# A change to a kernel

A Trainium2 kernel in raw Bass. Each change is traced through the code before it is run; then its result is given, and at the end why.

## The inputs

From the reference program:

~~~python
D_MODEL = 1024
BATCH = 1
SEQ = 256
DEPTH = 1
CHUNK = 64
Q_BLOCK = 128
SB_HEADS = 8
SB_HEAD_DIM = 64
DA_HEADS = 4
DA_HEAD_DIM = 64
SB_WIDTH = SB_HEADS * SB_HEAD_DIM
DA_WIDTH = DA_HEADS * 2 * DA_HEAD_DIM
IN_WIDTH = 3 * SB_WIDTH + 3 * DA_WIDTH
N_BRANCH = 2
ROPE_THETA = 500000.0
ROPE_DIM = DA_HEAD_DIM // 4
D_FF = ((8 * D_MODEL // 3 + 255) // 256) * 256
EPS = 1e-6
NEG_INF = -1e30
DEPTH_2 = 2
N_A = DEPTH_2 // 2
N_B = DEPTH_2 - N_A
RMS_EPS = 1e-6
FOX_HEADS = 16
FOX_HEAD_DIM = D_MODEL // FOX_HEADS
FOX_WIDTH = FOX_HEADS * FOX_HEAD_DIM
MLA_HEADS = 16
MLA_NOPE = 64
MLA_ROPE = 32
MLA_V = 64
KV_RANK = 4 * MLA_V
Q_RANK = 12 * MLA_V
ROPE_THETA_2 = 10000.0
D_FF_2 = ((8 * D_MODEL // 3 + 255) // 256) * 256
_drawn_inputs = setup_inputs
def setup_inputs(seed=0):
    out = dict(first_inputs(seed))
    for name, value in second_inputs(seed + 1).items():
        if name != "x":
            out[name + "_2"] = value
    return out
def setup_inputs(seed=0):
    import zlib
    import numpy as np
    out = dict(_drawn_inputs(seed))
    spreads = {}
    factors = {'g_q': 4.433,
     'g_k': 5.702,
     'lam_q1': 8.0,
     'lam_k2': 2.751,
     'g_sub': 4.644,
     'b_gate': 8.0,
     'g_ffn': 3.568,
     'attn_norm_2': 6.24,
     'ffn_norm_2': 3.477,
     'kv_norm_2': 8.0,
     'ckv_norm_2': 8.0,
     'cq_norm_2': 8.0,
     'final_norm_2': 2.785}
    for name, (base, spread) in spreads.items():
        noise = np.random.default_rng([zlib.crc32(name.encode()), seed]).standard_normal(out[name].shape)
        drawn = base * np.exp(spread * noise) if base else spread * noise
        out[name] = __import__('jax').numpy.asarray(drawn.astype(out[name].dtype))
    for name, factor in factors.items():
        out[name] = (out[name] * factor).astype(out[name].dtype)
    return out
~~~

## The kernel

This version passes the check below. Parts that the changes do not touch are left out, as marked.

~~~python
from contextlib import ExitStack
import numpy as np
import concourse.bass as bass
from concourse import mybir
P = 128
TOK = 256
D = 1024
NC = D // P
DFF = ((8 * D // 3 + 255) // 256) * 256
NG = DFF // 256
SLAB = 1024
SLOTS = 6
# ... lines 13 to 15 left out
HEADS = 16
# ... lines 17 to 19 left out
SB, DA, GATE, BRANCH, WOUT, FFN1 = 0, 12, 24, 40, 48, 56
FOX = FFN1 + 6 * NG
# ... lines 22 to 28 left out
GAP = UV + 2
# ... lines 30 to 44 left out
C_ID = 0
# ... lines 46 to 49 left out
C_NEG = 640
C_TRIF = 768
C_MCHUNK = 1024
C_MCAUSAL = 1408
C_COS = 1792
C_SIN = 2048
C_COLS = 2304
# ... lines 57 to 63 stand in the diff
MLA_LAST = 14
def trunk(nc, xT_d, slab_d, vec_d, con_d, pos_d, out_d):
    f32, f32r, i32 = mybir.dt.float32, mybir.dt.float32r, mybir.dt.int32
    ALU, ACT = mybir.AluOpType, mybir.ActivationFunctionType
    with ExitStack() as ctx:
        def sb(name, shape, dt=f32):
            return ctx.enter_context(nc.sbuf_tensor(name, shape, dt))
        def sem(name):
            return ctx.enter_context(nc.semaphore(name))
        stage = sb("stage", [P, SLOTS, SLAB])
        w_hi = sb("w_hi", [P, SLOTS, SLAB], f32r)
        w_lo = sb("w_lo", [P, SLOTS, SLAB], f32r)
        xT = sb("xT", [P, NC, TOK])
        a_pair = sb("a_pair", [P, NC, 2 * TOK], f32r)
        a_hi, a_lo = a_pair[:, :, 0:TOK], a_pair[:, :, TOK:2 * TOK]
        arena = sb("arena", [P, 10240])
        arena_r = sb("arena_r", [P, 8192], f32r)
        vec = sb("vec", [P, V_END])
        con = sb("con", [P, C_END])
        rB = sb("rB", [P, TOK])
        rQ = sb("rQ", [P, TOK])
        rKV = sb("rKV", [P, TOK])
        r_col = sb("r_col", [P, 2])
        sq = sb("sq", [P, 2 * TOK])
        pos = sb("pos", [P, TOK], i32)
        o_raw = sb("o_raw", [P, 2, TOK])
        forget = sb("forget", [P, 96])
        sumsq = sb("sumsq", [P, TOK])
        q_cos = sb("q_cos", [P, TOK])
        q_sin = sb("q_sin", [P, TOK])
        soft_s = sb("soft_s", [P, 2, 384])
        soft_p = sb("soft_p", [P, 2, 384])
        soft_t = sb("soft_t", [P, 2, 384])
        tmp = sb("tmp", [P, 6, TOK])
        small = sb("small", [P, 64])
        bank = [ctx.enter_context(nc.psum_tensor(f"bank{i}", [P, 512], f32)) for i in range(8)]
        def span(t, a, n):
            return t[:, a:a + n]
        def chunks(t, a, n):
            return t[:, a:a + n * TOK].rearrange("p (c t) -> p c t", t=TOK)
        sb_q, sb_k = chunks(arena, 0, 4), chunks(arena, 1024, 4)
        sb_v = span(arena, 2048, 1024).rearrange("p (t n) -> p t n", t=2)
        da_q, da_k = chunks(arena, 3072, 4), chunks(arena, 4096, 4)
        da_v = span(arena, 5120, 1024).rearrange("p (t n) -> p t n", t=2)
        gates = chunks(arena, 6144, 16)
        fox_q, fox_k = chunks(arena, 0, 8), chunks(arena, 2048, 8)
        fox_v = span(arena, 4096, 2048).rearrange("p (t n) -> p t n", t=2)
        mla_q, mla_k = chunks(arena, 0, 16), chunks(arena, 4096, 16)
        mla_v = span(arena, 8192, 2048).rearrange("p (t n) -> p t n", t=2)
        eps_v = span(arena, 8192, TOK)
        k_rope = span(arena, 3840, TOK)
        low = chunks(arena, 9216, 4)
        oa_hi, oa_lo = chunks(arena_r, 0, 4), chunks(arena_r, 1024, 4)
        ob_hi, ob_lo = chunks(arena_r, 2048, 4), chunks(arena_r, 3072, 4)
        ff_hi, ff_lo = chunks(arena_r, 0, 2), chunks(arena_r, 512, 2)
# ... lines 119 to 126 stand in the diff
        mo_hi, mo_lo = b_hi, b_lo
        wf = span(vec, V_WF, 128).rearrange("p (k h) -> p k h", h=HEADS)
        wf_split = sb("wf_split", [P, NC, 32], f32r)
        wf_hi, wf_lo = wf_split[:, :, 0:16], wf_split[:, :, 16:32]
        ident = span(con, C_ID, P)
        ones = span(con, C_ONES, P)
        eps = span(con, C_COLS, 1)
# ... lines 134 to 137 left out
        in_x = [sem(f"in_x{i}") for i in range(4)]
        in_vec, in_con, in_pos, out_done = (sem(n) for n in ("in_vec", "in_con", "in_pos", "out_done"))
        loaded = [sem(f"loaded{i}") for i in range(SLOTS)]
        hi_made, lo_made, slab_done = sem("hi_made"), sem("lo_made"), sem("slab_done")
        x_ready, ahi_ready, alo_ready = sem("x_ready"), sem("ahi_ready"), sem("alo_ready")
        bhi_ready, blo_ready = sem("bhi_ready"), sem("blo_ready")
        sum_done, r_ready, col_done, col_ready = sem("sum_done"), sem("r_ready"), sem("col_done"), sem("col_ready")
        qk_taken, v_taken = sem("qk_taken"), sem("v_taken")
        z_done, z_log, z_masked, incl_done, a_exp, a_masked, sbo_done, sbo_hi, sbo_lo = (
            sem(n) for n in ("z_done", "z_log", "z_masked", "incl_done", "a_exp", "a_masked",
                             "sbo_done", "sbo_hi", "sbo_lo"))
        g_taken, g_scaled, g_ready, branch_taken = (sem(n) for n in ("g_taken", "g_scaled", "g_ready", "branch_taken"))
        pair_sq, pair_sum, pair_r, pair_n, pair_ready = (
            sem(n) for n in ("pair_sq", "pair_sum", "pair_r", "pair_n", "pair_ready"))
        rot_done = [sem(f"rot_done{i}") for i in range(2)]
        lam_ready, lamx_ready, lamc_ready = sem("lam_ready"), sem("lamx_ready"), sem("lamc_ready")
        ds_done, ds_taken, ds_exp, dp_ready, dt_done, dt_taken, do_done, do_taken, dms_done, dr_ready, \
            dn_ready, do_hi, do_lo = (
                sem(n) for n in ("ds_done", "ds_taken", "ds_exp", "dp_ready", "dt_done", "dt_taken", "do_done",
                                 "do_taken", "dms_done", "dr_ready", "dn_ready", "do_hi", "do_lo"))
        mix_ready, mhi_ready, mlo_ready = sem("mix_ready"), sem("mhi_ready"), sem("mlo_ready")
        acc_done = sem("acc_done")
# ... lines 160 to 168 stand in the diff
            sem(n) for n in ("epsv_ready", "latms_ready", "lathi_ready", "latlo_ready", "latsum_done", "latr_ready", "latcol_done",
                             "latcol_ready"))
        uq_rotated, uq_nope, uk_taken, uv_taken, rope_ready, krope_ready = (
            sem(n) for n in ("uq_rotated", "uq_nope", "uk_taken", "uv_taken", "rope_ready",
                             "krope_ready"))
        uq_rope = [sem(f"uq_rope{i}") for i in range(8)]
        fin_made = sem("fin_made")
        trig_arg, trig_ready = sem("trig_arg"), sem("trig_ready")
# ... lines 177 to 183 stand in the diff
        def latent(i):
            if i < 6:
                return span(vec, V_CQ + i, 1), cq_hi[:, i, :], cq_lo[:, i, :]
            return span(vec, V_CKV + i - 6, 1), ckv_hi[:, i - 6, :], ckv_lo[:, i - 6, :]
        def lat_bank(i):
            return half((4, 0, 1, 2)[i % 4], 0)
        def gain(m, c):
            return span(vec, V_GAIN + 8 * m + c, 1)
# ... lines 192 to 200 left out
        def soft_bank(g):
            if g < HEADS:
                return bank[4 if g % 2 else 6]
            k = (g - HEADS) // 2
            if g % 2:
                return bank[3 if 2 * k < MLA_ROWS else 4]
            return bank[6]
# ... lines 208 to 212 left out
        def da_pair(p):
            return span(arena, (3072, 4096)[p % 2] + 2 * TOK * (p // 2), 2 * TOK)
# ... lines 215 to 229 left out
        def uq_packed(t, step):
            heads = 4 if step[0] == "R" else 2
# ... lines 232 to 245 left out
        def _(sp):
            for n in range(SLOTS):
                sp.dma_start(stage[:, n, :], slab_d[n]).then_inc(loaded[n], 16)
                if n == 0:
                    sp.dma_start(vec[:, :], vec_d).then_inc(in_vec, 16)
                    for i in range(4):
                        sp.dma_start(xT[:, 2 * i:2 * i + 2, :], xT_d[:, 2 * i:2 * i + 2, :]).then_inc(in_x[i], 16)
                if n == 4:
                    sp.dma_start(con[:, :], con_d).then_inc(in_con, 16)
                    sp.dma_start(pos[:, :], pos_d).then_inc(in_pos, 16)
            def load(n, at):
                m = n - SLOTS
                sp.wait_ge(lo_made, (uq_slab("B" + UQ_STEP[m][1]) if m in UQ_STEP else m) + 1)
                if n == GAP:
                    sp.dma_start(stage[:, n % SLOTS, 0:8], slab_d[at, :, 0:8]).then_inc(loaded[n % SLOTS], 16)
                else:
                    sp.dma_start(stage[:, n % SLOTS, :], slab_d[at]).then_inc(loaded[n % SLOTS], 16)
            def rotary_rows(g):
                sp.wait_ge(uq_rotated, g + 1)
                if g == 3:
                    sp.wait_ge(krope_ready, 16)
                for j in range(4):
                    for rows, t in zip((slice(64, 96), slice(96, 128)), uq_turned(g)):
                        sp.dma_start(mla_q[rows, 4 * g + j, :], t[32 * j:32 * j + 32, :]
                                     ).then_inc(uq_rope[2 * g + j // 2], 16)
            def ffn_loads(base, first=0):
                for n in range(base, base + 5):
                    load(n, n - first)
                with sp.Fori(0, NG - 1) as i:
                    for c, shift in enumerate((1, 1, -2, 0, 0, 0)):
                        n = base + 5 + c
                        sp.wait_ge(lo_made, i * SLOTS + (n + 1 - SLOTS))
                        sp.dma_start(stage[:, n % SLOTS, :],
# ... lines 279 to 281 left out
            def swap_halves(p):
                sp.wait_ge(pair_n, p + 1)
                if p == 0:
                    sp.wait_ge(swap_clear, 1)
                if p >= 2:
                    sp.wait_ge(pair_ready, p - 1)
                x = da_pair(p).rearrange("p (c t) -> p c t", t=TOK)
# ... lines 289 to 294 stand in the diff
                    swap_halves((6, 8, 11, 12).index(n - GATE))
# ... lines 296 to 301 stand in the diff
            for n in range(FFN2 + 6 * NG, FFN3):
                load(n, n + (0 if n < G0 else 4 if n < UK else -3 if n < GAP else -1))
                if n - UQ in (2, 8, 11, 14):
                    rotary_rows((2, 8, 11, 14).index(n - UQ))
            ffn_loads(FFN3, 1)
            for i, (c, count) in enumerate(OUT_PARTS[:-1]):
                sp.wait_ge(out_ready, i + 1)
                sp.dma_start(out_d[:, c:c + count, :], outT[:, c:c + count, :]).then_inc(out_done, 16)
            sp.wait_ge(out_done, 16 * len(OUT_PARTS))
        @block.tensor
        def _(pe):
            def mm(out, lhsT, rhs, start):
                return nc.tensor.matmul(out, lhsT, rhs, start=start, stop=True, skip_group_check=True)
# ... lines 315 to 323 left out
            def first_column_slabs(n, outs, m):
                pe.wait_ge(lo_made, n + len(outs))
                def product(i, k, low):
                    slot, w = (n + i) % SLOTS, slice(k * P, k * P + P)
# ... lines 328 to 340 left out
                for ins in last:
                    ins.then_inc(slab_done, 1)
            def column_slab(n, slot, out, hi=a_hi, lo=a_lo, kv=False):
# ... lines 344 to 348 left out
                last.then_inc(slab_done, 1)
            def row_slab(n, slot, x_hi, x_lo, first, free={}, order=range(NC), between=None):
# ... lines 351 to 357 left out
                last.then_inc(slab_done, 1)
            def last_rows(n, xs, hi_ready, lo_ready, head=4):
# ... lines 360 to 376 left out
                for c in range(head, NC):
                    for j, slot in enumerate((s0, s1)):
                        last = by_weights(slot, c * P, acc(c), *xs[j], False)
                        if c == NC - 1:
                            last.then_inc(slab_done, 1)
# ... lines 382 to 391 left out
            def qkv_slab(J, c, n, m):
# ... lines 393 to 413 left out
                last.then_inc(slab_done, 1)
# ... lines 415 to 450 left out
            def da_norm_sum(p):
# ... lines 452 to 456 left out
                mm(pair_bank(p)[:, :], con[:, C_PAIR:C_PAIR + P], sq[:, :], True).then_inc(pair_sum, 1)
            def da_scores(h):
# ... lines 459 to 461 left out
                for e in range(2):
                    r = slice(64 * e, 64 * e + 64)
# ... lines 464 to 466 left out
            def turn(probs, b):
                for i in range(3):
                    last = nc.tensor.transpose(b[:, i * P:(i + 1) * P], probs[:, i * P:(i + 1) * P], ident)
# ... lines 470 to 480 left out
                else:
                    pe.wait_ge(sbo_lo, 4)
                values(da_v, h, 128, soft_t[:, h % 2, :], half(5, 0)).then_inc(do_done, 1)
            def da_out_sum(h):
                pe.wait_ge(do_taken, h + 1)
                mm(half(1, 0), ones, sq[:, 0:TOK], True).then_inc(dms_done, 1)
# ... lines 487 to 502 stand in the diff
                if k == 0:
                    pe.wait_ge(uk_taken, 1)
                    pe.wait_ge(krope_ready, 16)
                    pe.wait_ge(latcol_ready, 1)
                    pe.wait_ge(uq_nope, 4)
                if k == 4:
                    pe.wait_ge(uk_taken, 2)
                pe.wait_ge(s_taken, HEADS + 2 * k)
                for g in (2 * k, 2 * k + 1):
                    for out, of_q, of_k in TILES:
                        last = mm(soft_bank(HEADS + g)[:, out], mla_q[:, g, of_q], mla_k[:, g, of_k], out.start == 0)
                    last.then_inc(s_done, 1)
# ... lines 515 to 526 left out
            def attend(n):
# ... lines 528 to 532 left out
                if n - 3 in FOX_AT:
                    outputs(FOX_AT[n - 3])
# ... lines 535 to 555 left out
            def wide_slab(n, slot, out):
# ... lines 557 to 561 left out
                last.then_inc(slab_done, 1)
# ... lines 563 to 631 left out
            for s in range(8):
# ... lines 633 to 647 left out
                last.then_inc(slab_done, 1)
                attend(n)
            rows_out(WOUT, lambda c: (b_hi[:, c, :], b_lo[:, c, :]), lambda c: (mhi_ready, c // 2 + 1),
                     lambda c: (mlo_ready, c // 2 + 1), head=2)
            ffn(0, FFN1)
            for J in range(4, 8):
                for c in range(6):
                    n = FOX + 6 * (J - 4) + c
                    qkv_slab(J, c, n, 2)
                    if n == FOX + 1:
                        pe.wait_ge(wf_ready, 1)
# ... lines 659 to 661 left out
                        last.then_inc(f_raw, 1)
                    if n == FOX + 2:
                        norm_sum(2)
                    if n == FOX + 3:
                        norm_cols(rB, r_ready, 3, bank[7][:, 0:2], col_done)
                    if n == FOX + 4:
                        pe.wait_ge(f_turned, 1)
                        for t in range(2):
                            last = nc.tensor.transpose(bank[7][:, 32 * t:32 * t + 32],
                                                       tmp[0:32, 0, t * P:(t + 1) * P], ident[0:32, 0:32])
# ... lines 672 to 683 stand in the diff
            ffn(1, FFN2)
            for i in range(9):
                n = DQ + i
                if i >= 4:
                    pe.wait_ge(latlo_ready, i - 3)
                if i == 0:
# ... lines 690 to 700 left out
            def keys_slab(e):
# ... lines 702 to 711 left out
                last.then_inc(slab_done, 1)
            def values_slab(e):
# ... lines 714 to 723 left out
                last.then_inc(slab_done, e - 1)
            def uq_step(step):
# ... lines 726 to 740 left out
                last.then_inc(slab_done, 1)
# ... lines 742 to 757 left out
            for c in range(NC):
# ... lines 759 to 766 left out
                else:
# ... lines 768 to 772 left out
                    last.then_inc(slab_done, 1)
# ... lines 774 to 784 left out
        def _(act):
# ... lines 786 to 790 left out
            def split_hi(n, slot, turn):
                act.wait_ge(loaded[slot], 16 * (turn + 1))
                nc.scalar.activation(w_hi[:, slot, :], stage[:, slot, :], ACT.Copy).then_inc(hi_made, 1)
            def next_hi(n):
                m = n + SLOTS
                if m < NSLAB:
                    act.wait_ge(slab_done, n + 1)
# ... lines 798 to 804 left out
                    else:
                        cols = (slice(None), m % SLOTS, slice(0, 8 if m == GAP else SLAB))
                        hi, raw = w_hi[cols], stage[cols]
                    nc.scalar.activation(hi, raw, ACT.Copy).then_inc(hi_made, 1)
# ... lines 809 to 837 left out
            def v_out(J, v, n):
                act.wait_ge(slab_done, n + 1)
                act.wait_ge(col_ready, 1 if J < 4 else 2)
                j = J % 2 if J < 4 else J - 4
                for t in range(2):
                    last = nc.scalar.activation(v[:, t, j * TOK:(j + 1) * TOK], half(V_BANK, t), ACT.Copy,
                                                scale=r_col[:, t:t + 1])
                last.then_inc(v_taken, 1)
            def latent_split(i):
                raw, (g, hi, _) = lat_bank(i), latent(i)
                act.wait_ge(slab_done, DQ + i + 1)
# ... lines 849 to 854 left out
                nc.scalar.activation(hi, raw, ACT.Copy, scale=g).then_inc(lathi_ready, 1)
# ... lines 856 to 861 left out
            def sb_high(c):
                for e in range(2):
# ... lines 864 to 866 left out
                    nc.scalar.activation(sp_hi[:, e, 0:384], soft_p[:, e, :], ACT.Copy).then_inc(sp_high, 1)
# ... lines 868 to 871 left out
            def sb_out(c):
                act.wait_ge(sbo_done, 2 * c + 2)
                nc.scalar.activation(oa_hi[:, c, :], half(5, 0), ACT.Copy).then_inc(sbo_hi, 1)
            def da_exp(h):
                act.wait_ge(ds_taken, h + 1)
                for e in range(2):
                    for t, cols in enumerate((slice(0, 128), slice(128, 384))):
                        i = 2 * e + t
                        last = nc.scalar.activation(soft_p[:, e, cols], soft_s[:, e, cols], ACT.Exp, scale=0.125,
                                                    bias=s_neg[:, i:i + 1], accum_out=s_sum[:, i:i + 1])
                last.then_inc(ds_exp, 1)
            def da_turned(h):
                act.wait_ge(dt_done, h + 1)
                nc.scalar.activation(soft_t[:, h % 2, :], bank[0][:, 0:384], ACT.Copy).then_inc(dt_taken, 1)
# ... lines 886 to 889 left out
            def da_out_norm(h):
# ... lines 891 to 893 left out
                inverse_rms(tmp[:, 4, :], half(1, 0), P).then_inc(dr_ready, 1)
            def da_out(h):
                act.wait_ge(dn_ready, h + 1)
                nc.scalar.activation(ob_hi[:, h, :], tmp[:, 5, :], ACT.Copy).then_inc(do_hi, 1)
            def exps(g):
                act.wait_ge(s_taken, g + 1)
                for t, cols in enumerate((slice(0, 128), slice(128, 384))):
                    i = 2 * (g % 2) + t
                    last = nc.scalar.activation(soft_p[:, g % 2, cols], soft_s[:, g % 2, cols], ACT.Exp,
                                                scale=0.125 if g < HEADS else rq_col[:, t:t + 1],
                                                bias=s_neg[:, i:i + 1], accum_out=s_sum[:, i:i + 1])
                last.then_inc(p_exp, 1)
            def turned(g):
                act.wait_ge(t_done, g + 1)
                nc.scalar.activation(soft_t[:, g % 2, :], bank[7][:, 0:384], ACT.Copy).then_inc(t_taken, 1)
            def out_hi(k):
                act.wait_ge(o_done, 2 * k + 2)
                nc.scalar.activation((fo_hi if k < 8 else mo_hi)[:, k % 8, :], half(5, 0), ACT.Copy).then_inc(o_hi, 1)
# ... lines 912 to 949 left out
            def silu(q, p, scaled, count):
                act.wait_ge(scaled, count)
                nc.scalar.activation(tmp[:, 2 + p, :], tmp[:, p, :], ACT.Silu).then_inc(silu_ready, 1)
            def ff_high(q, p):
                act.wait_ge(ff_made, q + 1)
                nc.scalar.activation(ff_hi[:, p, :], tmp[:, 4 + p, :], ACT.Copy).then_inc(ffhi_ready, 1)
            def low_out(n, i):
                act.wait_ge(slab_done, n + 1)
                nc.scalar.activation(low[:, i, :], half(4 + (0, 2, 1, 3)[i], 1), ACT.Copy).then_inc(low_taken, 1)
            def ffn_first(f, base):
                q = 22 * f
                for c in range(5):
                    n = base + c
                    if c == 1:
                        norm_end(2 * f + 1)
                        nc.scalar.preload_act_table_set("silu_and_others")
                        if f == 0:
                            act.wait_ge(trig_arg, 1)
                            nc.scalar.activation(q_cos[:, :], soft_s[:, 0, 0:TOK], ACT.Sin).then_inc(trig_ready, 1)
                            nc.scalar.activation(q_sin[:, :], soft_s[:, 1, 0:TOK], ACT.Sin).then_inc(trig_ready, 1)
# ... lines 970 to 978 left out
                    act.wait_ge(slab_done, n + 1)
                    split_hi(n + SLOTS, n % SLOTS, n // SLOTS + 1)
            def ffn_round(f, base, i, last=False):
                for c in range(5 if last else 6):
# ... lines 983 to 993 left out
                    if not last or n + SLOTS < NSLAB:
                        act.wait_ge(slab_done, n + 1)
# ... lines 996 to 1009 left out
            for c in range(NC):
                if c % 2 == 0:
                    act.wait_ge(in_x[c // 2], 16)
                nc.scalar.activation(a_hi[:, c, :], xT[:, c, :], ACT.Copy, scale=gain(0, c)).then_inc(ahi_ready, 1)
# ... lines 1014 to 1016 left out
            nc.scalar.activation(wf_hi, wf, ACT.Copy).then_inc(wfhi_ready, 1)
# ... lines 1018 to 1024 left out
            def pair_factor(p):
# ... lines 1026 to 1028 left out
                inverse_rms(tmp[:, 4:6, :].rearrange("p c t -> p (c t)"), pair_bank(p)[:, :], 64).then_inc(pair_r, 1)
# ... lines 1030 to 1032 left out
            for n in range(DA, GATE):
# ... lines 1034 to 1040 left out
                if n == DA:
                    nc.scalar.activation(tri, con[:, C_TRI:C_TRI + 2 * P], ACT.Copy).then_inc(tri_made, 1)
# ... lines 1043 to 1050 left out
            def gates_out(c):
# ... lines 1052 to 1054 left out
                nc.scalar.activation(x, x, ACT.Exp, scale=-1.0).then_inc(g_ready, 2)
# ... lines 1056 to 1068 left out
            for s in range(8):
# ... lines 1070 to 1072 left out
                if side:
                    act.wait_ge(mix_ready, j + 1)
                    nc.scalar.activation(b_hi[:, 2 * j:2 * j + 2, :], gates[:, 2 * j:2 * j + 2, :], ACT.Copy
                                         ).then_inc(mhi_ready, 1)
            rows_out(WOUT)
            after_rows(WOUT, 1)
# ... lines 1079 to 1083 left out
            for n in range(FOX, FOXO):
                if n == FOX + 2:
                    norm_end(2)
                if n == FOX + 5:
                    act.wait_ge(f_abs, 1)
                    log1p_exp(forget[:, 32:64]).then_inc(f_log, 1)
                if (n - FOX) % 6 == 5:
                    v_out(4 + (n - FOX) // 6, fox_v, n)
# ... lines 1092 to 1101 stand in the diff
            ffn(1, FFN2)
            norm_start(4)
            next_hi(after_ffn[1])
            next_hi(after_ffn[1] + 1)
            for i in range(9):
                n = DQ + i
                if i < 4:
                    for c in (2 * i, 2 * i + 1):
                        nc.scalar.activation(b_hi[:, c, :], xT[:, c, :], ACT.Copy, scale=gain(7, c)
# ... lines 1111 to 1121 left out
            def rope_keys():
                act.wait_ge(rope_ready, 2)
                nc.scalar.dma_start(mla_k[64:128, :, :],
                                    k_rope[64:128, :].unsqueeze(1).to_broadcast([64, HEADS, TOK])
                                    ).then_inc(krope_ready, 16)
            def values_out(e):
                act.wait_ge(slab_done, UV + e - 1)
                act.wait_ge(latcol_ready, 1)
                for t in range(2):
                    last = nc.scalar.activation(mla_v[:, t, 512 * (e - 2):512 * (e - 1)],
                                                bank[kv_banks(e)[t]][:, :], ACT.Copy, scale=r_col[:, t:t + 1])
                last.then_inc(uv_taken, 1)
            def uq_nope_out(step):
                pair = 2 * int(step[1]) + (step[0] == "B")
                act.wait_ge(slab_done, uq_slab(step) + 1)
# ... lines 1137 to 1161 left out
            for c in range(NC):
                act.wait_ge(x_ready, 8 * 5 + c + 1)
                nc.scalar.activation(squared[:, c, :], xT[:, c, :], ACT.Square).then_inc(fin_squared, 1)
                for i in {5: (0,), 7: (6, 7)}.get(c, ()):
                    nc.scalar.activation(gained[:, i, :], xT[:, i, :], ACT.Copy, scale=gain(6, i)).then_inc(fin_made, 1)
# ... lines 1167 to 1171 left out
        def _(dve):
# ... lines 1173 to 1181 left out
            def minus_hi(out, a, hi):
                return nc.vector.tensor_tensor(out, a, hi.bitcast(f32), ALU.subtract)
            def split_lo(n, slot):
                dve.wait_ge(hi_made, n + 1)
                minus_hi(w_lo[:, slot, :], stage[:, slot, :], w_hi[:, slot, :]).then_inc(lo_made, 1)
            def next_lo(n):
                m = n + SLOTS - LAG
                if m < NSLAB:
# ... lines 1190 to 1193 left out
                    else:
                        cols = (slice(None), m % SLOTS, slice(0, 8 if m == GAP else SLAB))
                        parts = w_lo[cols], stage[cols], w_hi[cols]
                    minus_hi(*parts).then_inc(lo_made, 1)
            def scaled_lo(out, x, g, hi):
                return nc.vector.scalar_tensor_tensor(out, x, g, hi.bitcast(f32), ALU.mult, ALU.subtract)
            def acc_ready(m, c, last_slab):
                if c < NC - 2:
                    dve.wait_ge(acc_done, 3 * (m - 1) + c // 2 + 1)
                else:
                    dve.wait_ge(slab_done, last_slab + 1)
            def residual(m, c, last_slab):
                acc_ready(m, c, last_slab)
                nc.vector.tensor_tensor(xT[:, c, :], xT[:, c, :], acc(c), ALU.add).then_inc(x_ready, 1)
# ... lines 1208 to 1220 left out
            def qk_out(J, c, n):
                q, k = ((sb_q, sb_k), (da_q, da_k), (fox_q, fox_k), (fox_q, fox_k))[J // 2]
# ... lines 1223 to 1225 left out
                dve.wait_ge(slab_done, n + 1)
# ... lines 1227 to 1232 left out
            def sb_softplus(c):
                for e in range(2):
                    dve.wait_ge(z_log, 2 * c + e + 1)
                    chain(nc.vector.scalar_tensor_tensor(soft_p[:, e, :], bank[6 + e][:, 0:384], 0.0,
                                                         soft_s[:, e, :], ALU.max, ALU.add))
                    own = soft_p[:, e, :].rearrange("p (b t) -> p b t", t=P)[:, 0:3:2, :]
                    below = con[:, C_TRI:C_TRI + P].unsqueeze(1).to_broadcast([P, 2, P])
                    nc.vector.scalar_tensor_tensor(own, below, 1.0, own, ALU.add, ALU.mult).then_inc(z_masked, 1)
                for e in range(2):
                    dve.wait_ge(sp_high, 2 * c + e + 1)
                    minus_hi(sp_lo[:, e, 0:384], soft_p[:, e, :], sp_hi[:, e, 0:384]).then_inc(sp_low, 1)
            def sb_out(c):
                dve.wait_ge(sbo_hi, c + 1)
# ... lines 1246 to 1252 stand in the diff
                dve.wait_ge(ds_done, h + 1)
                if h:
# ... lines 1255 to 1261 stand in the diff
                dve.wait_ge(ds_exp, h + 1)
                chain(nc.vector.reciprocal(s_inv[:, 0:4], s_sum[:, 0:4]))
                nc.vector.tensor_scalar(s_inv[:, 4:6], s_inv[:, 2:4], neg_lam, None, ALU.mult)
                for t, cols in enumerate(TILES):
                    last = nc.vector.tensor_scalar(soft_p[:, 0, cols], soft_p[:, 0, cols], s_inv[:, t:t + 1], None,
                                                   ALU.mult)
                chain(last)
                for t, cols in enumerate(TILES):
                    last = nc.vector.scalar_tensor_tensor(soft_p[:, 0, cols], soft_p[:, 1, cols],
                                                          s_inv[:, 4 + t:5 + t], soft_p[:, 0, cols], ALU.mult,
                                                          ALU.add)
                last.then_inc(dp_ready, 1)
            def da_out(h):
                dve.wait_ge(dr_ready, h + 1)
                if h:
                    dve.wait_ge(do_lo, h)
                nc.vector.scalar_tensor_tensor(tmp[:, 5, :], o_raw[:, h % 2, :], g_sub, tmp[:, 4, :], ALU.mult, ALU.mult
                                               ).then_inc(dn_ready, 1)
            def da_out_low(h):
                dve.wait_ge(do_hi, h + 1)
                minus_hi(ob_lo[:, h, :], tmp[:, 5, :], ob_hi[:, h, :]).then_inc(do_lo, 1)
            def maxima(g):
# ... lines 1284 to 1292 stand in the diff
                                            ).then_inc(s_taken, 1)
                else:
                    times(s_neg[:, i:i + 2], s_max[:, i:i + 2], rq_neg).then_inc(s_taken, 1)
            def probs(g):
                i = 2 * (g % 2)
                dve.wait_ge(p_exp, g + 1)
                chain(nc.vector.reciprocal(s_inv[:, i:i + 2], s_sum[:, i:i + 2]))
                for t, cols in enumerate(TILES):
                    last = nc.vector.tensor_scalar(soft_p[:, g % 2, cols], soft_p[:, g % 2, cols],
                                                   s_inv[:, i + t:i + t + 1], None, ALU.mult)
                last.then_inc(p_ready, 1)
            def out_low(k):
                hi, lo = (fo_hi, fo_lo) if k < 8 else (mo_hi, mo_lo)
                dve.wait_ge(o_hi, k + 1)
                minus_hi(lo[:, k % 8, :], half(5, 0), hi[:, k % 8, :]).then_inc(o_lo, 1)
            def attend_first(n):
# ... lines 1309 to 1311 left out
                if n - 2 in FOX_AT:
                    probs(2 * FOX_AT[n - 2] + 1)
                if n - 1 in FOX_AT:
                    probs(2 * FOX_AT[n - 1])
            def attend(n):
# ... lines 1317 to 1319 left out
                if n - 3 in FOX_AT:
                    out_low(FOX_AT[n - 3])
                if n in FOX_AT:
                    maxima(2 * FOX_AT[n])
                    maxima(2 * FOX_AT[n] + 1)
# ... lines 1325 to 1350 left out
            def gate(q, p, lows):
                both_halves(tmp[:, p, :], 4 + 2 * p, p, lows + 1).then_inc(gu_taken, 1)
                dve.wait_ge(gu_taken, q + 1)
                times(tmp[:, p, :], tmp[:, p, :], rB[:, :]).then_inc(gu_scaled, 1)
            def plain_gate(n, q):
                dve.wait_ge(slab_done, n + 1)
                times(tmp[:, 0, :], half(4, 0), rB[:, :]).then_inc(gu_taken, 1)
            def silu_out(q, p):
                dve.wait_ge(silu_ready, q + 1)
                times(tmp[:, p, :], tmp[:, 2 + p, :], rB[:, :]).then_inc(silu_scaled, 1)
            def up(q, p, lows, ups):
                both_halves(tmp[:, 4 + p, :], 5 + 2 * p, 2 + p, lows + 2).then_inc(up_taken, 1)
                dve.wait_ge(up_taken, ups + 1)
                dve.wait_ge(silu_scaled, q + 1)
                times(tmp[:, 4 + p, :], tmp[:, 4 + p, :], tmp[:, p, :]).then_inc(ff_made, 1)
            def plain_up(n, q, p):
                dve.wait_ge(slab_done, n + 1)
# ... lines 1368 to 1370 left out
            def ff_low(q, p):
                dve.wait_ge(ffhi_ready, q + 1)
                minus_hi(ff_lo[:, p, :], tmp[:, 4 + p, :], ff_hi[:, p, :]).then_inc(fflo_ready, 1)
# ... lines 1374 to 1438 left out
            dve.wait_ge(wfhi_ready, 1)
            minus_hi(wf_lo, wf, wf_hi).then_inc(wf_ready, 1)
            sign, sine = small[:, 6:7], con[:, C_SIN:C_SIN + TOK]
            nc.vector.tensor_tensor_reduce(out=tmp[:, 4, 0:P], in0=con[:, C_ROT:C_ROT + P], in1=con[:, C_NEG:C_NEG + P],
                                           scale=1.0, scalar=0.0, op0=ALU.mult, op1=ALU.add, accum_out=sign
# ... lines 1444 to 1452 left out
            def rotated_pair(p):
# ... lines 1454 to 1459 left out
                nc.vector.tensor_tensor(x, x, r, ALU.add).then_inc(pair_ready, 1)
# ... lines 1461 to 1474 left out
            for c in range(16):
# ... lines 1476 to 1484 left out
                dve.wait_ge(slab_done, n + 1)
# ... lines 1486 to 1494 left out
            for s in range(8):
# ... lines 1496 to 1502 left out
                dve.wait_ge(slab_done, n + 1)
# ... lines 1504 to 1522 left out
            nc.vector.tensor_scalar(cos_arg, cos_arg, 1.5707964, None, ALU.add)
            nc.vector.tensor_scalar(arg, ang, 3.1415925, -3.1415925, ALU.min, ALU.max).then_inc(trig_arg, 1)
            rows_out(WOUT)
            after_rows(WOUT, 1)
            ffn(0, FFN1)
            for n in range(FOX, FOXO):
                attend_first(n)
                J, c = 4 + (n - FOX) // 6, (n - FOX) % 6
                if n == FOX + 1:
                    dve.wait_ge(trig_ready, 2)
                if n == FOX + 3:
                    for i in range(3):
                        qk_out(4, i, FOX + i)
                if n == FOX + 4:
                    dve.wait_ge(f_raw, 1)
                    column(2, bank[7][:, 0:2])
                    times(tmp[0:32, 0, :], bank[7][0:32, TOK:2 * TOK], rB[0:32, :]).then_inc(f_turned, 1)
                if n == FOX + 5:
                    dve.wait_ge(f_done, 1)
                    for part in range(2):
                        for t in range(2):
                            out = forget[:, 16 * t:16 * t + 16]
                            last = nc.vector.tensor_tensor(
                                out, bank[7][:, 32 * t + 16 * part:32 * t + 16 * part + 16],
                                out if part else span(vec, V_BF, 16), ALU.add)
                        chain(last)
                    minus_abs(forget[:, 32:64], forget[:, 0:32]).then_inc(f_abs, 1)
                next_lo(n)
                if n == FOX + 5:
                    dve.wait_ge(f_log, 1)
                    nc.vector.scalar_tensor_tensor(forget[:, 64:96], forget[:, 0:32], 0.0, forget[:, 32:64],
# ... lines 1554 to 1564 stand in the diff
            ffn(1, FFN2)
            def key_value_low(c):
                dve.wait_ge(bhi_ready, c + 1)
                scaled_lo(b_lo[:, c, :], xT[:, c, :], gain(7, c), b_hi[:, c, :]).then_inc(blo_ready, 1)
            def mean_square(out, count):
                nc.vector.scalar_tensor_tensor(out, half(7, 0), 1.0 / count, eps_v, ALU.mult, ALU.add
                                               ).then_inc(latms_ready, 1)
            for i in range(9):
# ... lines 1573 to 1576 left out
                if i == 2:
                    dve.wait_ge(sum_done, 5)
                    nc.vector.tensor_scalar(eps_v, half(7, 0), EPS / D, EPS * EPS, ALU.mult, ALU.add
# ... lines 1580 to 1588 left out
                if i == 8:
                    b = lat_bank(8)
                    dve.wait_ge(slab_done, n + 1)
                    dve.wait_ge(r_ready, 5)
                    own, other, sign = b[64:96, :], b[96:128, :], con[96:128, C_COLS + 2:C_COLS + 3]
                    for r, of, at, op in ((slice(64, 96), q_cos, q_sin, ALU.add), (slice(96, 128), q_sin, q_cos, ALU.subtract)):
                        times(k_rope[r, :], own, of[64:96, :])
                        chain(nc.vector.scalar_tensor_tensor(tmp[r, 0, :], other, sign, at[96:128, :], ALU.mult, ALU.mult))
                        chain(nc.vector.tensor_tensor(k_rope[r, :], k_rope[r, :], tmp[r, 0, :], op))
                        times(k_rope[r, :], k_rope[r, :], rB[r, :]).then_inc(rope_ready, 1)
            def keys_out(e):
                dve.wait_ge(latr_ready, 2)
                dve.wait_ge(slab_done, UK + e + 1)
# ... lines 1602 to 1609 left out
            def uq_rope_out(g):
                dve.wait_ge(slab_done, uq_slab(f"R{g}") + 1)
# ... lines 1612 to 1640 left out
            def add_squares(c, out):
                dve.wait_ge(fin_squared, c + 2)
                nc.vector.tensor_tensor(out, squared[:, c, :], squared[:, c + 1, :], ALU.add).then_inc(fin_added, 1)
# ... lines 1644 to 1655 left out
            for c, count in OUT_PARTS:
                times(outT[:, c:c + count, :], gained[:, c:c + count, :],
                      rB[:, :].unsqueeze(1).to_broadcast([P, count, TOK])).then_inc(out_ready, 1)
        @block.gpsimd
        def _(pool):
# ... lines 1661 to 1664 left out
            def add_squares(start, count, first):
                pool.wait_ge(sq_first, first)
                for i in range(start, start + count):
# ... lines 1668 to 1670 left out
                    nc.gpsimd.tensor_tensor(sumsq[:, :], sumsq[:, :], sq[:, (i % 2) * TOK:(i % 2 + 1) * TOK],
                                            ALU.add).then_inc(sq_added, 1)
            add_squares(0, 7, 1)
            nc.gpsimd.memset(tmp[:, 0:4, :], 0.0).then_inc(swap_clear, 1)
            for part in (sp_hi, sp_lo):
                nc.gpsimd.memset(part[:, :, 384:512].bitcast(f32), 0.0).then_inc(pad_clear, 1)
            for c in range(4):
                for e in range(2):
                    pool.wait_ge(a_exp, 2 * c + e + 1)
# ... lines 1680 to 1693 stand in the diff
def _constants():
    con = np.zeros((P, C_END), np.float32)
    p, f = np.arange(P)[:, None], np.arange(P)[None, :]
    con[:, C_ID:C_ID + P] = p == f
    con[:, C_ONES:C_ONES + P] = 1
    con[:, C_PAIR:C_PAIR + P] = p // 64 == f // 64
    half = ROPE_DIM // 2
    for m in range(P):
        if m % 64 < half:
            con[m + half, C_ROT + m] = -1
        elif m % 64 < ROPE_DIM:
            con[m - half, C_ROT + m] = 1
    con[:, C_TRI:C_TRI + P] = -1.0 * (p >= f)
    con[:, C_NEG:C_NEG + P] = -1
    con[:, C_TRIF:C_TRIF + P] = -8.0 * (p <= f)
    con[:, C_TRIF + P:C_TRIF + TOK] = -8
    for at, seen in ((C_MCHUNK, f // 64 <= p // 64), (C_MCAUSAL, f <= p)):
        for b in (0, 2):
            con[:, at + b * P:at + (b + 1) * P] = np.where(seen, 0, -1e30)
    inv = np.float32(500000.0) ** (-np.arange(0, ROPE_DIM, 2, dtype=np.float32) / np.float32(ROPE_DIM))
    ang = (np.arange(TOK, dtype=np.float32)[None, :] * inv[:, None]).astype(np.float32)
    con[:, C_COS:C_COS + TOK] = 1
    for m in range(P):
        if m % 64 < ROPE_DIM:
            con[m, C_COS:C_COS + TOK] = np.cos(ang[m % half])
            con[m, C_SIN:C_SIN + TOK] = np.sin(ang[m % half])
    con[:, C_COLS] = EPS
    inv = np.float32(10000.0) ** (-np.arange(0, 16, dtype=np.float32) * np.float32(2.0) / np.float32(32))
    con[64:, C_COLS + 1] = np.tile(inv, 4)
    con[64:, C_COLS + 2] = np.repeat([1, 1, -1, 1], 16)
    return con
def _slabs(a):
    def blocks(w, k, n):
        return w.reshape(k, P, n).transpose(1, 0, 2).reshape(P, k * n)
    def cols(w, n0):
# ... lines 1729 to 1796 left out
~~~

## The check

Each version is built for the chip and then run in the instruction-level simulator with its race detector on. The run must end, and the outputs must be finite and agree with the reference within bounds. A version can fail by a data race, a semaphore race, a deadlock, NaN or inf, wrong values, a read of memory that it has not written, or a refusal by the build. The simulator fills memory that was never written with NaN and refuses most reads of bytes that still belong to an earlier tile. The race detector takes semaphore waits and drains, with what follows from them, as order. Queue order serves between TensorE's matmuls and transposes, except in the row-tile case below; on another engine it does not order a compute instruction's write after an earlier compute instruction's read, whatever the distance. It also counts as data races, when nothing orders them, two engines on one PSUM bank and 32-partition quadrant, reads included; two matmuls from different row tiles of one tiling mode into one bank and quadrant; and two Pool instructions in which different Q7 cores both read or both write the same 16 partitions, the cores being counted from each operand's start partition. A wait on an engine's compute instruction covers its earlier compute instructions. Most reads of SBUF or PSUM bytes last written under another tensor's name are refused, padding included.

## Change 1, to the kernel above

~~~diff
--- before.py
+++ after.py
@@ -57,7 +57,7 @@
 C_END = 2307
 SB_AT = {DA + 3 * c: c for c in range(4)}
 DA_AT = {GATE + 1 + 3 * h: h for h in range(4)}
-FOX_AT = {FOX + s: k for k, s in enumerate((6, 8, 10, 12, 15, 17, 21, 23))}
+FOX_AT = {FOX + s: k for k, s in enumerate((7, 9, 11, 13, 15, 17, 21, 23))}
 MLA_STEPS = "V0 V1 R1 A1 B1 R2 A2 B2 R3 A3 B3".split()
 MLA_ROWS = len(MLA_STEPS)
 MLA_AT = {2 * k: k for k in range(8)}
@@ -119,8 +119,10 @@
         fo_hi, fo_lo = chunks(arena_r, 0, 8), chunks(arena_r, 2048, 8)
         sp_hi, sp_lo = (span(arena_r, at, 1024).rearrange("p (e n) -> p e n", e=2) for at in (4096, 5120))
         tri = span(arena_r, 6144, 2 * P)
-        pick = sb("pick", [P, HEADS], f32r)
-        decay = span(arena_r, 6144, 384)
+        decay = chunks(arena, 6144, 16)
+        decay_rows = o_raw[0:HEADS, 0, :]
+        rows_d = nc.dram_tensor("decay_dram", (HEADS, TOK), f32, kind="Internal").ap()
+        bias = tmp[:, :, :].rearrange("p c t -> p (c t)").rearrange("p (i n) -> p i n", i=4)
         cq_hi, cq_lo = chunks(arena_r, 0, 6), chunks(arena_r, 1536, 6)
         ckv_hi, ckv_lo = chunks(arena_r, 3072, 2), chunks(arena_r, 3584, 2)
         b_hi, b_lo = chunks(arena_r, 4096, 8), chunks(arena_r, 6144, 8)
@@ -160,9 +162,10 @@
         low_taken, gu_taken, gu_scaled, silu_ready, up_taken, ff_made, ffhi_ready, fflo_ready = (
             sem(n) for n in ("low_taken", "gu_taken", "gu_scaled", "silu_ready", "up_taken", "ff_made", "ffhi_ready",
                              "fflo_ready"))
-        wf_ready, wfhi_ready, f_done, f_abs, f_log, f_ready, c_done, pick_ready, chi_ready, decay_ready = (
-            sem(n) for n in ("wf_ready", "wfhi_ready", "f_done", "f_abs", "f_log", "f_ready", "c_done", "pick_ready",
-                             "chi_ready", "decay_ready"))
+        wf_ready, wfhi_ready, f_done, f_abs, f_log, f_ready, c_done, rows_ready, bias_ready = (
+            sem(n) for n in ("wf_ready", "wfhi_ready", "f_done", "f_abs", "f_log", "f_ready", "c_done",
+                             "rows_ready", "bias_ready"))
+        decay_in = [sem(f"decay_in{i}") for i in range(8)]
         s_done, s_taken, p_exp, p_ready, t_done, t_taken, o_done, o_hi, o_lo = (
             sem(n) for n in ("s_done", "s_taken", "p_exp", "p_ready", "t_done", "t_taken", "o_done", "o_hi", "o_lo"))
         epsv_ready, latms_ready, lathi_ready, latlo_ready, latsum_done, latr_ready, latcol_done, latcol_ready = (
@@ -177,7 +180,8 @@
         out_ready, fin_squared, fin_added, fin_gained = (sem(n) for n in ("out_ready", "fin_squared", "fin_added", "fin_gained"))
         sq_made, sq_added, sq_first = sem("sq_made"), sem("sq_added"), sem("sq_first")
         silu_scaled = sem("silu_scaled")
-        pick_clear, f_raw, f_turned = sem("pick_clear"), sem("f_raw"), sem("f_turned")
+        f_raw, f_turned = sem("f_raw"), sem("f_turned")
+        rows_out_done = sem("rows_out_done")
         swap_clear, sine_signed = sem("swap_clear"), sem("sine_signed")
         tri_made, pad_clear, sp_high, sp_low = (sem(n) for n in ("tri_made", "pad_clear", "sp_high", "sp_low"))
         dve_step, act_step = sem("dve_step"), sem("act_step")
@@ -289,6 +293,13 @@
                 for head in (0, 64):
                     for to, at in ((head, head + 8), (head + 8, head)):
                         sp.dma_start(da_swapped(p)[to:to + 8, :, :], x[at:at + 8, :, :]).then_inc(rot_done[p % 2], 16)
+            def decay_out(k):
+                if k == 0:
+                    sp.wait_ge(rows_ready, 1)
+                    sp.dma_start(rows_d, decay_rows).then_inc(rows_out_done, 16)
+                    sp.wait_ge(rows_out_done, 16)
+                sp.dma_start(decay[:, 2 * k:2 * k + 2, :],
+                             rows_d[2 * k:2 * k + 2, :].unsqueeze(0).to_broadcast([P, 2, TOK])).then_inc(decay_in[k], 16)
             for n in range(SLOTS, FFN1):
                 load(n, n)
                 if n - GATE in (6, 8, 11, 12):
@@ -296,6 +307,8 @@
             ffn_loads(FFN1)
             for n in range(FOX, FOXO):
                 load(n, n + {1: 1, 2: -1}.get((n - FOX) % 6, 0))
+                if FOX + 15 <= n < FOX + 23:
+                    decay_out(n - FOX - 15)
             for n in range(FOXO, FFN2):
                 load(n, n)
             ffn_loads(FFN2)
@@ -487,16 +500,14 @@
             TILES = ((slice(0, 128), slice(0, P), slice(0, P)), (slice(128, 384), slice(P, TOK), slice(0, TOK)))
             def fox_scores(k):
                 pe.wait_ge(qk_taken, 16 + 2 * (k + 1))
-                pe.wait_ge(decay_ready, 2)
                 if k:
                     pe.wait_ge(s_taken, 2 * k)
                 heads = [(soft_bank(2 * k + e), 2 * k + e, slice(64 * e, 64 * e + 64)) for e in range(2)]
                 for out, of_q, of_k in TILES:
                     for b, g, r in heads:
-                        mm(b[:, out], fox_q[r, k, of_q], fox_k[r, k, of_k], out.start == 0)
-                for b, g, r in heads:
-                    r = slice(r.start, r.start + 48)
-                    mm(b[:, 0:384], pick[r, g:g + 1].to_broadcast([48, P]), decay[r, :], False).then_inc(s_done, 1)
+                        last = mm(b[:, out], fox_q[r, k, of_q], fox_k[r, k, of_k], out.start == 0)
+                        if out.start:
+                            last.then_inc(s_done, 1)
             def mla_scores(k):
                 pe.wait_ge(uq_nope, 2 * k + 2)
                 pe.wait_ge(uq_rope[k], 64)
@@ -672,12 +683,9 @@
                         last.then_inc(f_done, 1)
                     if n == FOX + 5:
                         pe.wait_ge(f_ready, 1)
-                        for r in (0, 64):
-                            out = bank[7][r:r + 16, 256:512]
-                            mm(bank[7][r:r + 16, 128:256], forget[:, 64:80], con[:, C_TRIF:C_TRIF + P], True)
-                            mm(out, forget[:, 64:80], con[:, C_TRIF:C_TRIF + TOK], True)
-                            last = mm(out[:, P:TOK], forget[:, 80:96], con[:, C_TRIF:C_TRIF + P], False)
-                        last.then_inc(c_done, 1)
+                        out = bank[7][0:HEADS, TOK:2 * TOK]
+                        mm(out, forget[:, 64:80], con[:, C_TRIF:C_TRIF + TOK], True)
+                        mm(out[:, P:TOK], forget[:, 80:96], con[:, C_TRIF:C_TRIF + P], False).then_inc(c_done, 1)
                     attend(n)
             rows_out(FOXO, lambda c: (fo_hi[:, c, :], fo_lo[:, c, :]), lambda c: (o_hi, c + 1),
                      lambda c: (o_lo, c + 1), free={0: (qk_taken, 32), 6: (v_taken, 8)})
@@ -1092,10 +1100,7 @@
                 next_hi(n)
                 if n == FOX + 5:
                     act.wait_ge(c_done, 1)
-                    act.wait_ge(pick_ready, 4)
-                    for r in (0, 64):
-                        last = nc.scalar.activation(decay[r:r + 16, :], bank[7][r:r + 16, 128:512], ACT.Copy)
-                    last.then_inc(chi_ready, 1)
+                    nc.scalar.activation(decay_rows, bank[7][0:HEADS, TOK:2 * TOK], ACT.Copy).then_inc(rows_ready, 1)
                 attend(n)
             rows_out(FOXO)
             after_rows(FOXO, 3)
@@ -1246,7 +1251,7 @@
                 minus_hi(oa_lo[:, c, :], half(5, 0), oa_hi[:, c, :]).then_inc(sbo_lo, 1)
             def masked_max(i, b, mask, s, cols):
                 return nc.vector.tensor_tensor_reduce(
-                    out=s[:, cols], in0=b[:, cols], in1=con[:, mask + cols.start:mask + cols.stop], scale=1.0,
+                    out=s[:, cols], in0=b[:, cols], in1=mask[:, cols], scale=1.0,
                     scalar=-3.0e38, op0=ALU.add, op1=ALU.max, accum_out=s_max[:, i:i + 1])
             TILES = (slice(0, 128), slice(128, 384))
             def da_max(h):
@@ -1255,7 +1260,7 @@
                     dve.wait_ge(ds_exp, h)
                 for e in range(2):
                     for t, cols in enumerate(TILES):
-                        last = masked_max(2 * e + t, bank[6 + e], C_MCHUNK, soft_s[:, e, :], cols)
+                        last = masked_max(2 * e + t, bank[6 + e], span(con, C_MCHUNK, 384), soft_s[:, e, :], cols)
                 chain(last)
                 nc.vector.tensor_scalar(s_neg[:, 0:4], s_max[:, 0:4], -0.125, None, ALU.mult).then_inc(ds_taken, 1)
             def da_probs(h):
@@ -1284,9 +1289,12 @@
                 dve.wait_ge(s_done, g + 1)
                 if g >= 2:
                     dve.wait_ge(p_exp, g - 1)
-                i = 2 * (g % 2)
+                i, mask = 2 * (g % 2), span(con, C_MCAUSAL, 384)
+                if g < HEADS:
+                    dve.wait_ge(bias_ready, g + 1)
+                    mask = bias[:, g % 4, :]
                 for t, cols in enumerate(TILES):
-                    last = masked_max(i + t, soft_bank(g), C_MCAUSAL, soft_s[:, g % 2, :], cols)
+                    last = masked_max(i + t, soft_bank(g), mask, soft_s[:, g % 2, :], cols)
                 chain(last)
                 if g < HEADS:
                     nc.vector.tensor_scalar(s_neg[:, i:i + 2], s_max[:, i:i + 2], -0.125, None, ALU.mult
@@ -1554,11 +1562,6 @@
                                                    ALU.min, ALU.subtract).then_inc(f_ready, 1)
                 if n >= FOX + 3 and c < 4:
                     qk_out(J, c, n)
-                if n == FOX + 5:
-                    dve.wait_ge(chi_ready, 1)
-                    for a in (0, 64):
-                        minus_hi(decay[a + 32:a + 48, :], bank[7][a:a + 16, 128:512], decay[a:a + 16, :]
-                                 ).then_inc(decay_ready, 1)
                 attend(n)
             rows_out(FOXO)
             after_rows(FOXO, 3)
@@ -1680,14 +1683,15 @@
                     below(soft_t[:, e, :]).then_inc(a_masked, 1)
             for m in range(1, 5):
                 add_squares(add_index(m), 7, m + 1)
-                if m == 1:
-                    pool.wait_ge(slab_done, WOUT + NC)
-                    nc.gpsimd.memset(decay[:, :].bitcast(f32), 0.0)
-                    nc.gpsimd.memset(pick[:, :].bitcast(f32), 0.0).then_inc(pick_clear, 1)
-                    pool.wait_ge(pick_clear, 1)
-                    for a in range(0, P, 32):
-                        nc.gpsimd.tensor_copy(pick[a:a + 16, :], ident[a:a + 16, a:a + 16]).then_inc(pick_ready, 1)
-                        pool.wait_ge(pick_ready, a // 32 + 1)
+                if m == 2:
+                    for g in range(HEADS):
+                        pool.wait_ge(decay_in[g // 2], 32)
+                        if g >= 4:
+                            pool.wait_ge(s_taken, g - 3)
+                        for cols, keys in ((slice(0, P), slice(0, P)), (slice(P, 384), slice(0, TOK))):
+                            last = nc.gpsimd.tensor_tensor(bias[:, g % 4, cols], decay[:, g, keys],
+                                                           con[:, C_MCAUSAL + cols.start:C_MCAUSAL + cols.stop], ALU.add)
+                        last.then_inc(bias_ready, 1)
             add_squares(add_index(5) - 6, 5, 6)
             add_squares(add_index(5) - 1, 1, 7)
             add_squares(add_index(5), 7, 8)
~~~

### Trace

1. The diff in order.
   - `FOX_AT` offsets become 7, 9, 11, 13, 15, 17, 21, 23.
   - `pick` goes. `decay` becomes 16 chunks of fp32 `arena` from column 6144. `decay_rows` is `o_raw[0:16, 0, :]`, `rows_d` is a new DRAM tensor, and `bias` is a four-slot view of `tmp`.
   - Semaphores `pick_ready`, `chi_ready`, `decay_ready` and `pick_clear` go. `rows_ready`, `bias_ready`, `rows_out_done` and eight `decay_in` come.
   - SP gains `decay_out(k)`, called for n from FOX+15 to FOX+22.
   - `fox_scores` drops the pick matmul and the `decay_ready` wait. The decay sum becomes two matmuls into `bank[7][0:16, 256:512]`.
   - ACT copies that to `decay_rows`.
   - `masked_max` takes a mask AP, and `maxima` waits on `bias_ready` for g < 16.
   - DVE loses its `minus_hi` into `decay`.
   - Pool loses the pick setup and gains a 16-head bias loop at m == 2.

2. Shapes. `decay` covers columns 6144 to 6144 + 16·256 = 10240, exactly the end of `arena`. `tmp` has 6·256 = 1536 columns, which is 4·384, so `bias[:, g % 4, :]` has slots of 384. The mask columns 0:128 and 128:384 fit. `con[:, 1408 + 0 : 1408 + 128]` and `con[:, 1536:1792]` end at C_COS. All fit.

3. PSUM sum. `forget[:, 64:80]` is 128 × 16, so the output is 16 partitions by 256, matching `bank[7][0:HEADS, TOK:2 * TOK]`. The first matmul starts the group and the second adds into its upper 128 columns without start; PSUM accumulates there because the first has just set those bits. DVE's earlier reads of bank 7 come before `f_ready`, which PE waits on. ACT reads after `c_done` 1, so writer and reader are ordered.

4. Does `turn` overwrite bank 7 before ACT has read it, now that `decay_ready` no longer gates the scores? The scores of k = 0 go to banks 4 and 6, not 7. A transpose into bank 7 follows `p_ready`, from `p_exp`, from `s_taken`, from `bias_ready`, from `decay_in[0]`, from `rows_ready`, which is on ACT's read. That chain closes the question.

5. `fox_scores` increments. For TILES entry 0, `out.start` is 0 and no increment is made. For entry 1, `out.start` is 128 and each of two heads increments `s_done` once. After k = 0 the count is 2, after k = 7 it is 16. `maxima(g)` waits for g+1, and the MLA counts remain on top of 16.

6. Rows to DRAM. `sp.wait_ge(rows_ready, 1)` precedes the store; `rows_out_done` gets 16 and SP waits for 16 before the broadcast load. The Trainium skill's DMA page says that the full increment means the data landed and that placing both DMAs on the same queue is not a substitute for the wait. Here the wait is present. The source is `[1, 2, 256]` broadcast to `[128, 2, 256]`, a legal repeated source.

7. Does SP reach `decay_out(k)` before DVE needs it? `load(FOX + 15, ...)` waits for `lo_made` of FOX+10, a split DVE makes in `next_lo` of n = FOX + 3 + LAG. Head 0's maxima stand at n = FOX+7. LAG is in left-out lines, so this margin depends on an unseen constant; with a LAG of up to 4 it holds. For k = 7 the load FOX+22 wants `lo_made` FOX+17, made in n = FOX + 10 + LAG, against maxima at FOX+23. No cycle is shown by these lines.

8. Now the Pool handshake. Increments of `decay_in`: the only call is the last line of `decay_out`, one `sp.dma_start(...)` with `.then_inc(decay_in[k], 16)`. The calls come from `decay_out(n - FOX - 15)` for n = FOX+15 … FOX+22, so k = 0, 1, …, 7, each once. The load inside `if k == 0` increments `rows_out_done`, not `decay_in[0]`. Thus `decay_in[0]` ends at 16, `decay_in[3]` at 16, `decay_in[7]` at 16.

9. Waits: `pool.wait_ge(decay_in[g // 2], 32)`. For g = 0 this asks `decay_in[0]` for 32; g = 1 asks the same, g = 7 asks `decay_in[3]` for 32 and g = 15 asks `decay_in[7]` for 32. Could one transfer add 32? The increment is written as 16, and the skill's DMA page has the engines and the sequencer together bring it to that number. Two heads travel in one transfer of shape `[P, 2, TOK]`, not in two. Could a left-out line add the rest? The name is introduced by this diff and every changed line is printed, so unmarked context cannot increment it. The value stays at 16.

10. Consequence. Pool stops at g = 0 before its first `tensor_tensor`, so `bias_ready` stays 0. DVE in `attend(FOX + 7)` calls `maxima(0)` and waits for `bias_ready` 1. `s_taken` stays 0, ACT's `exps(0)` never starts, PE gets no `p_ready` and in time no split slab, and SP stops on `lo_made`. The output is never written.

11. Remaining places, briefly. Reuse of `bias` slot g % 4 for g = 4 waits for `s_taken` 1, which follows DVE's read of slot 0. Pool's first bias write to `tmp` would follow `decay_in[0]`, hence `rows_ready`, after the transposes that read `tmp[0:32, 0, :]` at FOX+4. The loads into `decay` follow ACT's row copy and the DVE split of slab FOX+9, both behind FFN1's use of `low` at 9216. `o_raw` was last read for `da_out`, ahead of the branch output. All Pool operands are in SBUF.

12. Weighing. Everything before head 0's bias appears ordered, and the bias wait is unsatisfiable on every schedule: 32 asked, 16 ever given. No race among the accesses actually reached was found. The forecast is that the run stops with Pool on `decay_in[0]` and DVE on `bias_ready`.

Verdict before the run: it deadlocks (chance of passing: 2 in 100).

### Result

The version deadlocked.

~~~text
DeadlockException: Deadlock detected!
simulate(): machine quiescent with 32 timeline(s) still parked — deadlock:
  core 0 I-2981: parked on SemWait { wait: SyncWait { sync_type: semaphore, id: 196, ant_name: Some("p_ready"), wait_mode: sem_ge_imm, wait_value: Some(1), wait_reg: None }, receive_overhead_ns: 29 }
  core 0 I-310: parked on SemWait { wait: SyncWait { sync_type: semaphore, id: 115, ant_name: Some("lo_made"), wait_mode: sem_ge_imm, wait_value: Some(135), wait_reg: None }, receive_overhead_ns: 0 }
  core 0 I-6362: parked on SemWait { wait: SyncWait { sync_type: semaphore, id: 194, ant_name: Some("s_taken"), wait_mode: sem_ge_imm, wait_value: Some(1), wait_reg: None }, receive_overhead_ns: 8 }
[cut]
~~~

## Trying a fix

Steps 8 to 10 found this fault. The message's `s_taken` 1 and `p_ready` 1 are what `exps(0)` and the first `turn` need behind the missing bias. `lo_made` 135 fits SP's load of slab FOX+18, so `decay_out(0)` was likely issued; only Pool's count of 32 is wrong.

~~~diff
--- before.py
+++ after.py
@@ -1686,5 +1686,5 @@
                 if m == 2:
                     for g in range(HEADS):
-                        pool.wait_ge(decay_in[g // 2], 32)
+                        pool.wait_ge(decay_in[g // 2], 16)
                         if g >= 4:
                             pool.wait_ge(s_taken, g - 3)
~~~

Each `decay_in[k]` receives one increment of 16, covering both heads of the pair, so 16 is reachable and still means that the whole transfer landed. Pool then makes the first four biases, and slot reuse follows `s_taken`. The new risk is that code never reached so far, such as the reuse of `tmp` and `arena` around FFN2 or the values of the bias, hides a second fault. The printed orderings appear sufficient, which makes a pass likely. Chance of passing: 88 in 100.

The patched version passed the check.

The pass confirms that a wait for 16 lets all sixteen biases be made and that no second fault appears in the simulator; the patched version was not run on a chip. The patch cures the fault and adds no order. It gives up neither an overlap nor a part of the change. The one wait line serves all eight `decay_in` semaphores, so no other place needs mending. The try's placing of `decay_out(0)` rests on reading the `lo_made` wait as SP's, since the message names no engine. If it is SP's, the printed loop issues `decay_out(0)` to `decay_out(2)` before that wait.

## Why change 1 failed

The rule is that a DMA adds its completion increment once for the transfer, however many heads it carries. The Trainium skill's DMA page says that the full 16 means all data landed, so 16 also protects both heads of a pair. Before the change `fox_scores` waited for `decay_ready` 2, and DVE's two `minus_hi` instructions supplied exactly 2. A chip would hang too, because nothing else raises `decay_in` (not run).

The trace in hindsight. The forecast was right. Steps 8 and 9 decided it, and step 10 followed the stop through to the other engines.

Step 8 miscalls the store to `rows_d` inside `if k == 0` a load, which does not touch the count.

Step 7 left its margin open on the unprinted LAG. If SP waited for `lo_made` 135 and DVE stopped in `attend(FOX + 7)` after `next_lo`, 134 slabs had been split, which gives LAG = 2, inside the limit of 4. The patched version shows that SP does reach `decay_out` in time. Step 11 rests partly on left-out lines for the last uses of `low` and `o_raw`. The passing run settles its ordering doubts for the simulator only.

To carry over. When a change adds a DMA that carries several items and a consumer that waits per item, total the increments that each semaphore receives from the transfers actually issued and compare that total with the waited value.
